# A change to a kernel

A Trainium2 kernel in Tile. Each change is traced through the code before it is run; then its result is given, and at the end why.

## The inputs

From the reference program:

~~~python
D_MODEL = 1024
BATCH = 1
SEQ = 2048
DEPTH = 1
D_INNER = D_MODEL
HEAD_DIM = 64
N_HEADS = D_INNER // HEAD_DIM
N_MIXERS = 2
GRID_W = 64
NA_ROWS = 8
NA_COLS = 16
NA_QBLOCK = 16
NA_KBLOCK = NA_QBLOCK + NA_COLS
DIL_PAIRS = ((128, 1), (512, 4), (2048, 16))
N_DIL_GROUPS = len(DIL_PAIRS)
RMS_EPS = 1e-6
NEG_INF = -1e30
kernel_name = "hybrid_natten_dilated_encoder"
_drawn_inputs = setup_inputs
def setup_inputs(seed: int = 0) -> dict:
    key = jax.random.key(seed)
    ks = jax.random.split(key, 10)
    f32 = jnp.float32
    n_in_a = 4 * D_INNER
    n_in_b = (3 * N_DIL_GROUPS + 1) * D_INNER
    return {
        "x": jax.random.normal(ks[0], (BATCH, SEQ, D_MODEL), f32),
        "norm_0": 1.0 + 0.02 * jax.random.normal(ks[1], (D_MODEL,), f32),
        "w_in_0": jax.random.normal(ks[2], (D_MODEL, n_in_a), f32) * D_MODEL ** -0.5,
        "rpb_0": 0.02 * jax.random.normal(ks[3], (N_HEADS, 2 * NA_ROWS - 1, 2 * NA_COLS - 1), f32),
        "w_out_0": jax.random.normal(ks[4], (D_INNER, D_MODEL), f32) * D_INNER ** -0.5,
        "norm_1": 1.0 + 0.02 * jax.random.normal(ks[5], (D_MODEL,), f32),
        "w_in_1": jax.random.normal(ks[6], (D_MODEL, n_in_b), f32) * D_MODEL ** -0.5,
        "w_out_1": jax.random.normal(ks[7], (D_INNER, D_MODEL), f32) * D_INNER ** -0.5,
        "norm_f": 1.0 + 0.02 * jax.random.normal(ks[8], (D_MODEL,), f32),
    }
def setup_inputs(seed=0):
    import zlib
    import numpy as np
    out = dict(_drawn_inputs(seed))
    spreads = {}
    factors = {'norm_0': 8.0, 'rpb_0': 24.106, 'norm_f': 8.985}
    for name, (base, spread) in spreads.items():
        noise = np.random.default_rng([zlib.crc32(name.encode()), seed]).standard_normal(out[name].shape)
        drawn = base * np.exp(spread * noise) if base else spread * noise
        out[name] = __import__('jax').numpy.asarray(drawn.astype(out[name].dtype))
    for name, factor in factors.items():
        out[name] = (out[name] * factor).astype(out[name].dtype)
    return out
~~~

## The kernel

This version passes the check below.

~~~python
from contextlib import ExitStack
import numpy as np
import concourse.bass as bass
import concourse.tile as tile
from concourse import mybir
from concourse._compat import with_exitstack
from concourse.masks import make_identity
F32 = mybir.dt.float32
F32R = mybir.dt.float32r
BF16 = mybir.dt.bfloat16
I32 = mybir.dt.int32
AF = mybir.ActivationFunctionType
OP = mybir.AluOpType
PSUM = bass.MemoryType.PSUM
DRAM = bass.MemoryType.DRAM
S, D, H, HD = 2048, 1024, 16, 64
ROWS, GW, KH, KW = 32, 64, 8, 16
NK = D // 128
NU = 4 * D // 256
NP = H // 2
RPB_ROWS, RPB_W = 26, 32
EPS = 1e-6
NEG = -1e30
KEY_ROWS = [(0, 11), (4, 19), (12, 27), (20, 32)]
KEY_COLS = [(0, 24), (8, 40), (24, 56), (40, 64)]
ROW_TYPE = [0, 1, 1, 2]
COL_TYPE = [0, 1, 1, 2]
TYPE_ROWS = [(0, 11), (-4, 11), (-4, 8)]
TYPE_COLS = [(0, 24), (-8, 24), (-8, 16)]
MASK_N = [[(u1 - u0) * (v1 - v0) for v0, v1 in TYPE_COLS] for u0, u1 in TYPE_ROWS]
MASK_ALL = sum(sum(n) for n in MASK_N)
KINDS = {"q": 0, "k": 4, "v": 8, "g": 12}
def mask_table():
    out = []
    for t, (u0, u1) in enumerate(TYPE_ROWS):
        T = (0, 1, 3)[t]
        for c, (v0, v1) in enumerate(TYPE_COLS):
            C = (0, 1, 3)[c]
            qr = T * 8 + np.arange(8)[:, None, None, None]
            qc = C * 16 + np.arange(16)[None, :, None, None]
            kr = T * 8 + np.arange(u0, u1)[None, None, :, None]
            kc = C * 16 + np.arange(v0, v1)[None, None, None, :]
            rs = np.clip(qr - KH // 2, 0, ROWS - KH)
            cs = np.clip(qc - KW // 2, 0, GW - KW)
            ok = (kr >= rs) & (kr < rs + KH) & (kc >= cs) & (kc < cs + KW)
            out.append(np.where(ok, 0.0, NEG).astype(np.float32).reshape(128, -1))
    return np.concatenate(out, axis=1)
def blocks(T):
    r0, r1 = KEY_ROWS[T]
    out = []
    for g in range(r0 // 4, (r1 + 3) // 4):
        halves = [h for h in range(2) if abs(2 * T + h - g) <= 1]
        out.append((g, 4 * g - r0, min(4, r1 - 4 * g), halves[0] * 64, len(halves) * 64))
    return out
@with_exitstack
def build(ctx, tc, x, xt, wg, rpb, w_out, n0, nf, masks, out):
    nc = tc.nc
    ctx.enter_context(tc.manual_schedule())
    dram = ctx.enter_context(tc.tile_pool(name="dram", bufs=1, space=DRAM))
    q_hi = [dram.tile([128, S], F32, name=f"q_hi{p}") for p in range(NP)]
    q_lo = [dram.tile([128, S], F32, name=f"q_lo{p}") for p in range(NP)]
    k_hi = [dram.tile([128, S], F32, name=f"k_hi{p}") for p in range(NP)]
    k_lo = [dram.tile([128, S], F32, name=f"k_lo{p}") for p in range(NP)]
    sgd = [dram.tile([128, S], F32, name=f"sgd{p}") for p in range(NP)]
    vd = [dram.tile([2, 4, GW, 8, 128], F32, name=f"vd{u}") for u in range(4)]
    ogd = [dram.tile([128, NP, 512], F32, name=f"ogd{T}") for T in range(4)]
    def pool(name, bufs):
        p = ctx.enter_context(tc.tile_pool(name=name, bufs=bufs))
        return lambda shape, dt, nm: p.tile(shape, dt, name=nm, tag=name)
    one = ctx.enter_context(tc.tile_pool(name="one", bufs=1))
    xs = pool("xs", 32)
    wp = pool("wp", 8)
    raw = pool("raw", 6)
    kp = pool("kp", 4)
    qp = pool("qp", 4)
    vp = pool("vp", 6)
    sp = pool("sp", 2)
    xp = pool("xp", 4)
    pa = pool("pa", 2)
    mp = pool("mp", 8)
    ep = pool("ep", 4)
    ev = pool("ev", 8)
    rbp = pool("rbp", 4)
    dgp = pool("dgp", 1)
    tiny = ctx.enter_context(tc.tile_pool(name="tiny", bufs=6))
    banks = ctx.enter_context(tc.tile_pool(name="banks", bufs=8, space=PSUM))
    def bank(n, name):
        return banks.tile([128, n], F32, name=name, tag="bank")
    ident = one.tile([128, 128], F32, name="ident")
    make_identity(nc, ident)
    ones = one.tile([128, 128], F32, name="ones")
    nc.vector.memset(ones, 1.0)
    mk = one.tile([128, MASK_ALL], BF16, name="mk")
    rt = one.tile([128, 16], F32, name="rt")
    g0 = one.tile([128, NK], F32, name="g0")
    acc = one.tile([128, 512], F32, name="acc")
    nc.sync.dma_start(g0, n0)
    def rsqrt(y, m, n):
        h = tiny.tile([128, 8], I32, name="h")[:, :n]
        a = tiny.tile([128, 8], F32, name="a")[:, :n]
        nc.vector.tensor_scalar(h, m.bitcast(I32), 1, None, op0=OP.arith_shift_right)
        nc.vector.tensor_scalar(y.bitcast(I32), h, -1, 0x5F3759DF, op0=OP.mult, op1=OP.add)
        for _ in range(3):
            nc.vector.tensor_tensor(a, y, y, OP.mult)
            nc.vector.scalar_tensor_tensor(a, a, -0.5, m, op0=OP.mult, op1=OP.mult)
            nc.vector.scalar_tensor_tensor(y, a, 1.5, y, op0=OP.add, op1=OP.mult)
    def load_masks():
        nc.sync.dma_start(mk, masks)
    hh, hl = {}, {}
    rb = {}
    raws, wh, wl = {}, {}, {}
    woh, wol = {}, {}
    def load_item(it):
        kind, a, b = it
        if kind in "tr":
            return
        t = raw([128, 512], F32, "raw")
        raws[it] = t
        if kind in "xs":
            nc.sync.dma_start(t, xt[a * 128:(a + 1) * 128, b * 512:(b + 1) * 512])
        elif kind == "w":
            u = a[0]
            nc.sync.dma_start(t.rearrange("p (k c) -> p k c", c=256), wg[u, :, 2 * b:2 * b + 2, :])
        else:
            nc.sync.dma_start(t, w_out[a * 128:(a + 1) * 128, b * 512:(b + 1) * 512])
    def square(k, t, c):
        if k == 0:
            nc.scalar.activation(acc, t, AF.Square)
        else:
            sq = ev([128, 512], F32, "sq")
            nc.scalar.activation(sq, t, AF.Square)
            (nc.vector if k % 2 or c == 0 else nc.gpsimd).tensor_tensor(acc, acc, sq, OP.add)
    def use_item(it):
        kind, a, b = it
        if kind == "t":
            return stats(b)
        if kind == "r":
            return spread_rstd(b)
        t = raws.pop(it)
        if kind == "x":
            h, l = xs([128, 512], F32R, "hh"), xs([128, 512], F32R, "hl")
            hh[a, b], hl[a, b] = h, l
            nc.scalar.activation(h, t, AF.Copy, scale=g0[:, a:a + 1])
            nc.vector.scalar_tensor_tensor(l, t, g0[:, a:a + 1], h.bitcast(F32), op0=OP.mult, op1=OP.subtract)
            if b < 2:
                square(a, t, b)
        elif kind == "s":
            square(a, t, b)
        elif kind == "w":
            if b % 2 == 0:
                wh[a, b // 2] = wp([128, 4, 256], F32R, "wh")
                wl[a, b // 2] = wp([128, 4, 256], F32R, "wl")
            t = t.rearrange("p (k c) -> p k c", c=256)
            s = slice(b % 2 * 2, b % 2 * 2 + 2)
            h, l = wh[a, b // 2], wl[a, b // 2]
            nc.scalar.activation(h[:, s], t, AF.Copy)
            (nc.gpsimd if b % 2 and state["half"] > 0 else nc.vector).tensor_tensor(l[:, s], t, h[:, s].bitcast(F32), OP.subtract)
        else:
            h, l = xs([128, 512], F32R, "woh"), xs([128, 512], F32R, "wol")
            woh[a, b], wol[a, b] = h, l
            nc.scalar.activation(h, t, AF.Copy)
            (nc.gpsimd if b else nc.vector).tensor_tensor(l, t, h.bitcast(F32), OP.subtract)
    dgs = {}
    def stats(c):
        p = bank(16, "prt")
        for i in range(4):
            nc.tensor.matmul(p[:, i:i + 1], acc[:, i * 128:(i + 1) * 128], ones[:, :1], start=True, stop=True)
        m = tiny.tile([128, 8], F32, name="m")[:, :4]
        nc.vector.tensor_scalar(m, p[:, :4], 1.0 / D, EPS, op0=OP.mult, op1=OP.add)
        rsqrt(rt[:, 4 * c:4 * c + 4], m, 4)
        dg = dgs[c] = dgp([128, 512], F32, "dg")
        for i in range(4):
            nc.vector.tensor_scalar(dg[:, i * 128:(i + 1) * 128], ident, rt[:, 4 * c + i:4 * c + i + 1], None,
                                    op0=OP.mult)
    def spread_rstd(c):
        p = bank(512, "prb")
        nc.tensor.matmul(p, ones, dgs.pop(c), start=True, stop=True)
        rb[c] = rbp([128, 512], F32, "rb")
        nc.scalar.activation(rb[c], p, AF.Copy)
    halves = []
    for ph in range(2):
        cs = (2 * ph, 2 * ph + 1)
        for j in range(4):
            first, last = j == 0, j == 3
            us = [(k, j) for k in "kqvg"]
            groups = [us[:2], us[2:3], us[3:]] if first else ([us[:1], us[1:2], us[2:]] if last else [[u] for u in us])
            for g in groups:
                for c in cs:
                    halves += [(k, j, ph, c) for k, j in g]
    last_use = {}
    for n, (k, j, ph, c) in enumerate(halves):
        last_use["w", (KINDS[k] + j, ph)] = n
        last_use["x", c] = n
    end = len(halves)
    extra = {("q", 1, 1): [("s", b, 2) for b in range(NK)],
             ("v", 1, 1): [("t", 0, 2)],
             ("g", 1, 1): [("r", 0, 2)],
             ("k", 2, 1): [("s", b, 3) for b in range(NK)],
             ("q", 2, 1): [("t", 0, 3)],
             ("v", 2, 1): [("r", 0, 3)]}
    items, seen = [], set()
    for n, (k, j, ph, c) in enumerate(halves):
        a = (KINDS[k] + j, ph)
        wi = [("w", a, b) for b in range(4)] if a not in seen else []
        xi = [("x", b, c) for b in range(NK)] if c not in seen else []
        seen |= {a, c}
        if n == 0:
            for b in range(4):
                items += [wi[b], xi[2 * b], xi[2 * b + 1]]
        else:
            items += [("t", 0, 0)] if c == 1 and xi else []
            items += xi + wi if ph else wi + xi
            if n == 4:
                items += [("t", 0, 1)]
        if ph == 0 and (k, j, c) in extra:
            items += extra[k, j, c]
    items += [("o", a, b) for b in range(2) for a in range(NK)]
    AHEAD = 5
    state = dict(used=0, loaded=0, half=-1, done_halves=0)
    def may_use(it):
        kind, a, b = it
        d = state["done_halves"]
        if kind == "w":
            live = {i[1] for i in items[:state["used"]] if i[0] == "w" and last_use["w", i[1]] >= d}
            return a in live or len(live) < 2
        if kind == "x":
            return sum(last_use["x", i] >= d for i in {i[2] for i in items[:state["used"]] if i[0] == "x"} - {b}) < 2
        if kind == "o":
            return last_use["x", 2 + b] < d
        return True
    def load_ahead():
        while state["loaded"] < min(len(items), state["used"] + AHEAD):
            load_item(items[state["loaded"]])
            state["loaded"] += 1
    def consume(n):
        for _ in range(n):
            load_ahead()
            if state["used"] == len(items) or not may_use(items[state["used"]]):
                return
            it = items[state["used"]]
            state["used"] += 1
            use_item(it)
    def need(it):
        while it in items[state["used"]:]:
            before = state["used"]
            consume(1)
            assert state["used"] > before, (it, items[state["used"]])
    def tiled(t):
        return t.rearrange("p (r C c) -> p C r c", r=8, c=16)
    def blocked(t):
        return t.rearrange("p (C r c) -> p C r c", r=8, c=16)
    pending = []
    clock = [0.0]
    later = []
    def store(key, lag, f):
        n = len(later)
        while n and later[n - 1][0] > clock[0] + lag:
            n -= 1
        later.insert(n, (clock[0] + lag, key, f))
    def due(n):
        clock[0] += n
        while later and later[0][0] <= clock[0]:
            later.pop(0)[2]()
    written = set()
    def must(*keys):
        assert all(k in written for k in keys), keys
        for n in range(len(later) - 1, -1, -1):
            if later[n][1] in keys:
                for _ in range(n + 1):
                    later.pop(0)[2]()
                break
    def flush(c):
        if c not in rb:
            spread_rstd(c)
        while pending:
            pending.pop(0)()
    def evac(kind, hp, c, p):
        while sum(e[1][0] in "kqg" for e in later) > 1:
            later.pop(0)[2]()
        s = slice(c * 512, c * 512 + 512)
        tmp = ev([128, 512], F32, "tmp")
        if kind == "k":
            nc.vector.tensor_tensor(tmp, p, rb[c], OP.mult)
        else:
            nc.vector.tensor_tensor(blocked(tmp), tiled(p), tiled(rb[c]), OP.mult)
        if kind == "g":
            sg = ev([128, 512], F32, "sg")
            nc.scalar.activation(sg, tmp, AF.Tanh, scale=0.5)
            nc.vector.scalar_tensor_tensor(sg, sg, 1.0, tmp, op0=OP.add, op1=OP.mult)
            written.add(("g", hp, c))
            store(("g", hp, c), 12, lambda: nc.sync.dma_start(sgd[hp][:, s], sg))
            return
        hi = ev([128, 512], F32R, "hi")
        lo = ev([128, 512], F32R, "lo")
        if kind == "q":
            nc.scalar.activation(hi, tmp, AF.Copy, scale=HD ** -0.5)
            nc.vector.scalar_tensor_tensor(lo, tmp, HD ** -0.5, hi.bitcast(F32), op0=OP.mult, op1=OP.subtract)
        else:
            nc.scalar.activation(hi, tmp, AF.Copy)
            nc.gpsimd.tensor_tensor(lo, tmp, hi.bitcast(F32), OP.subtract)
        dh, dl = (q_hi, q_lo) if kind == "q" else (k_hi, k_lo)
        written.add((kind, hp, c))
        store((kind, hp, c), 12, lambda: (nc.sync.dma_start(dh[hp][:, s], hi.bitcast(F32)),
                                          nc.sync.dma_start(dl[hp][:, s], lo.bitcast(F32))))
    def group(w, a, c):
        p = bank(512, "pp")
        cols = slice(a * 128, a * 128 + 128)
        for k in range(NK):
            if k in (3, 6):
                consume(1)
            nc.tensor.matmul(p, wh[w, k // 4][:, k % 4, cols], hh[k, c], start=(k == 0), stop=False)
            yield 1
            nc.tensor.matmul(p, wh[w, k // 4][:, k % 4, cols], hl[k, c], start=False, stop=False)
            yield 1
            nc.tensor.matmul(p, wl[w, k // 4][:, k % 4, cols], hh[k, c], start=False, stop=(k == NK - 1))
            yield 1
        return p
    def group_v(w, t):
        c, o = divmod(t, 4)
        o = slice(o * 128, o * 128 + 128)
        p = bank(256, "pv")
        for k in range(NK):
            h, l = wh[w, k // 4][:, k % 4], wl[w, k // 4][:, k % 4]
            nc.tensor.matmul(p, hh[k, c][:, o], h, start=(k == 0), stop=False)
            yield 0.53
            nc.tensor.matmul(p, hh[k, c][:, o], l, start=False, stop=False)
            yield 0.53
            nc.tensor.matmul(p, hl[k, c][:, o], h, start=False, stop=(k == NK - 1))
            yield 0.53
        v = ev([128, 256], F32, "v")
        nc.scalar.activation(v, p, AF.Copy, scale=rt[:, t:t + 1])
        dst = vd[w[0] - 8].rearrange("h r c g d -> g (r c) h d")[t // 2, t % 2 * 128:t % 2 * 128 + 128]
        written.add(("v", w[0] - 8, t))
        store(("v", w[0] - 8, t), 8, lambda: nc.sync.dma_start(dst, v.rearrange("p (h d) -> p h d", h=2)))
    def first_groups(w):
        ps = [bank(512, "pp") for _ in range(2)]
        for k in range(NK):
            need(("x", k, 0))
            need(("w", w, k // 2))
            for a, p in enumerate(ps):
                cols = slice(a * 128, a * 128 + 128)
                h, l = wh[w, k // 4][:, k % 4, cols], wl[w, k // 4][:, k % 4, cols]
                nc.tensor.matmul(p, h, hh[k, 0], start=(k == 0), stop=False)
                nc.tensor.matmul(p, h, hl[k, 0], start=False, stop=False)
                nc.tensor.matmul(p, l, hh[k, 0], start=False, stop=(k == NK - 1))
        return ps
    def projections():
        for n, (kind, j, ph, c) in enumerate(halves):
            state["half"] = n
            w = (KINDS[kind] + j, ph)
            if n == 0:
                for a, p in enumerate(first_groups(w)):
                    pending.append(lambda a=a, p=p: evac("k", a, 0, p))
                yield 1
            elif kind == "v":
                for i in range(4):
                    consume(2)
                    for b in range(4):
                        need(("w", w, b))
                    yield from group_v(w, 4 * c + i)
            else:
                for a in range(2):
                    if n == len(halves) - 1:
                        load_og(0) if a == 0 else split_og(0)
                    consume(2 if n < 4 else 1)
                    for b in range(4):
                        need(("w", w, b))
                    for k in range(NK):
                        need(("x", k, c))
                    p = yield from group(w, a, c)
                    pending.append(lambda kind=kind, hp=2 * j + a, c=c, p=p: evac(kind, hp, c, p))
                    if n == 1 and not a:
                        need(("t", 0, 0))
                    if n == 3 and not a:
                        need(("t", 0, 1))
                    if n > 3 or n and a and n != 2:
                        flush(c)
            state["done_halves"] = n + 1
    KT, VT, QT, EM, SG, E = {}, {}, {}, {}, {}, {}
    OG = {}
    order = [(p, 0) for p in range(NP)]
    order += [(p, T) for p in range(6) for T in (1, 2, 3)]
    order += [(p, T) for T in (1, 2, 3) for p in (6, 7)]
    pairs = [(p, T, (h, h + 1)) for p, T in order for h in (0, 2)]
    N = len(pairs)
    def width(C):
        return KEY_COLS[C][1] - KEY_COLS[C][0]
    def load_qk(p, T):
        r0, r1 = KEY_ROWS[T]
        n = (r1 - r0) * GW
        must(*[("k", p, c) for c in range(r0 // 8, (r1 + 7) // 8)], ("q", p, T))
        KT[p, T] = []
        for src in (k_hi, k_lo):
            t = kp([128, 960], F32R, "kt")
            KT[p, T].append(t.rearrange("p (r c) -> p r c", c=GW))
            nc.sync.dma_start(t[:, :n].bitcast(F32), src[p][:, r0 * GW:r1 * GW])
        QT[p, T] = []
        for src in (q_hi, q_lo):
            t = qp([128, 512], F32R, "qt")
            QT[p, T].append(t)
            nc.sync.dma_start(t.bitcast(F32), src[p][:, T * 512:T * 512 + 512])
    def load_v(p, T, C):
        r0, r1 = KEY_ROWS[T]
        g0_, g1_ = r0 // 4, (r1 + 3) // 4
        c0, c1 = KEY_COLS[C]
        must(*[("v", p // 2, t) for t in range(r0 // 2, 2 * g1_)])
        t = vp([128, 4, 128], F32, "vt")
        VT[p, T, C] = t
        src = vd[p // 2][p % 2].rearrange("r c g d -> r c (g d)")
        nc.sync.dma_start(t[:4 * (c1 - c0), :g1_ - g0_].rearrange("p g d -> p (g d)"),
                          src[:, c0:c1, g0_ * 128:g1_ * 128])
    def load_sg(p, T):
        must(("g", p, T))
        SG[p, T] = sp([128, 512], F32, "sgt")
        nc.sync.dma_start(SG[p, T], sgd[p][:, T * 512:T * 512 + 512])
    def load_e(p):
        for s in range(2):
            t = ep([128, 480], F32, "e")
            E[p, s] = t.rearrange("p (u v) -> p u v", v=32)
            nc.sync.dma_start(t, rpb[2 * p + s])
    def bias(p, ty, cty):
        m0 = sum(sum(n) for n in MASK_N[:ty]) + sum(MASK_N[ty][:cty])
        (u0, u1), (v0, v1) = TYPE_ROWS[ty], TYPE_COLS[cty]
        n = MASK_N[ty][cty]
        sh = lambda a: a.rearrange("p (u v) -> p u v", v=v1 - v0)
        for s in range(2):
            t = mp([128, 480], F32, "em")[:, :n]
            EM[p, ty, cty, s] = t
            (nc.vector if s else nc.gpsimd).tensor_tensor(
                sh(t), E[p, s][:, u0 + 4:u1 + 4, v0 + 8:v1 + 8], sh(mk[:, m0:m0 + n]), OP.add)
    X, PT, O, ST = {}, {}, {}, {}
    def scores(i):
        p, T, cs = pairs[i]
        kh, kl = KT[p, T]
        qh, ql = QT[p, T]
        r0, r1 = KEY_ROWS[T]
        got = []
        for C in cs:
            c0, c1 = KEY_COLS[C]
            qs = slice(C * 128, C * 128 + 128)
            pst = [bank((r1 - r0) * (c1 - c0), f"s{s}") for s in range(2)]
            for m, (qq, kk) in enumerate(((qh, kh), (qh, kl), (ql, kh))):
                for s in range(2):
                    a = slice(s * 64, s * 64 + 64)
                    nc.tensor.matmul(pst[s], qq[a, qs], kk[a, :r1 - r0, c0:c1], start=(m == 0), stop=(m == 2))
            got.append((C, pst))
        for C, pst in got:
            n = (r1 - r0) * width(C)
            ST[i, C] = st = tiny.tile([128, 6], F32, name="st")
            X[i, C] = [xp([128, 480], F32, f"x{s}")[:, :n] for s in range(2)]
            for s in range(2):
                nc.vector.tensor_tensor_reduce(X[i, C][s], pst[s], EM[p, ROW_TYPE[T], COL_TYPE[C], s], -1.0, 1e38,
                                               OP.add, OP.min, st[:, s:s + 1])
            for s in range(2):
                nc.scalar.activation(X[i, C][s], X[i, C][s], AF.Exp, bias=st[:, s:s + 1], scale=-1.0,
                                     accum_out=st[:, 2 + s:3 + s])
    def normalise(i):
        for C in pairs[i][2]:
            st = ST.pop((i, C))
            nc.vector.reciprocal(st[:, 4:6], st[:, 2:4])
            for s in range(2):
                nc.gpsimd.tensor_scalar(X[i, C][s], X[i, C][s], st[:, 4 + s:5 + s], 0.5, op0=OP.mult, op1=OP.mult)
    def turn(dst, i, C, s, blk, q0, nq):
        g, lr, nr = blk[:3]
        w = width(C)
        nc.tensor.transpose(dst[:nr * w], X[i, C][s][q0:q0 + nq, lr * w:(lr + nr) * w],
                            ident[q0:q0 + nq, q0:q0 + nq])
    def split(T):
        bl = blocks(T)
        return [b for b in bl if b[4] == 128], [b for b in bl if b[4] == 64]
    def turns(i):
        p, T, cs = pairs[i]
        full, part = split(T)
        halves_ = [full + [b for b in part if b[3] == 64 * h] for h in range(2)]
        for C in cs:
            t = PT[i, C] = pa([128, 768], F32, "pta")
            slots = t.rearrange("p (n h q) -> p h n q", h=2, q=64)
            ph = [bank(384, f"ph{h}") for h in range(2)]
            for j in range(3):
                for s in range(2):
                    for h in range(2):
                        if j < len(halves_[h]):
                            o = j * 128 + s * 64
                            turn(ph[h][:, o:o + 64], i, C, s, halves_[h][j], 64 * h, 64)
            for h in range(2):
                four = sum(b[2] == 4 for b in halves_[h])
                k = 4 * width(C)
                put = (lambda o, i_: nc.scalar.activation(o, i_, AF.Copy)) if h else nc.vector.tensor_copy
                put(slots[:k, h, :2 * four], ph[h][:k, :128 * four].rearrange("p (n q) -> p n q", q=64))
                if four < len(halves_[h]):
                    k = halves_[h][four][2] * width(C)
                    put(slots[:k, h, 2 * four:2 * four + 2],
                        ph[h][:k, 128 * four:128 * four + 128].rearrange("p (n q) -> p n q", q=64))
    def values(i):
        p, T, cs = pairs[i]
        full, part = split(T)
        if cs[0] == 0:
            O[p, T] = bank(512, "o")
        o = O[p, T]
        g0_ = KEY_ROWS[T][0] // 4
        vt = {C: VT.pop((p, T, C)) for C in cs}
        for C in cs:
            X.pop((i, C))
        def product(C, s, blk, t, at, first, last):
            g, lr, nr, q0, nq = blk
            k = nr * width(C)
            nc.tensor.matmul(o[s * 64:s * 64 + 64, C * 128 + q0:C * 128 + q0 + nq],
                             vt[C][:k, g - g0_, s * 64:s * 64 + 64], t[:k, at:at + nq],
                             start=first, stop=last, skip_group_check=True)
        for C in cs:
            for b, blk in enumerate(full):
                for s in range(2):
                    product(C, s, blk, PT[i, C], b * 256 + s * 128, b == 0, False)
            for h, blk in enumerate(part):
                for s in range(2):
                    product(C, s, blk, PT[i, C], 512 + s * 128 + blk[3], False, h == len(part) - 1)
            del PT[i, C]
        if cs[1] == 3:
            og = ev([128, 512], F32, "og")
            nc.vector.tensor_tensor(og, o, SG.pop((p, T)), OP.mult)
            written.add(("og", p, T))
            store(("og", p, T), 8, lambda: nc.sync.dma_start(ogd[T][:, p], og))
    late = {}
    def late_loads():
        nfb = [ev([128, 512], F32, "nfb") for _ in range(2)]
        for j in range(2):
            nc.sync.dma_start(nfb[j], bass.AP(tensor=nf.tensor, offset=nf.offset + 512 * j,
                                              ap=[[0, 128], [1, 512]]))
        late["nf"] = nfb
    RES, G = {}, {}
    tiles = S // 128
    def og_ready(n):
        return n < tiles and all(("og", p, n // 4) in written for p in range(NP))
    def load_og(n):
        T, i = divmod(n, 4)
        must(*[("og", p, T) for p in range(NP)])
        G[n] = t = wp([128, NK, 128], F32, "ograw")
        nc.sync.dma_start(t, ogd[T][:, :, i * 128:i * 128 + 128])
    def load_res(n):
        RES[n] = [raw([128, 512], F32, "xr") for _ in range(2)]
        for j in range(2):
            nc.sync.dma_start(RES[n][j], x[n * 128:n * 128 + 128, 512 * j:512 * j + 512])
    def split_og(n):
        t = G[n]
        h, l = wp([128, NK, 128], F32R, "gh"), wp([128, NK, 128], F32R, "gl")
        for j in range(2):
            s = slice(4 * j, 4 * j + 4)
            nc.scalar.activation(h[:, s], t[:, s], AF.Copy)
            nc.vector.tensor_tensor(l[:, s], t[:, s], h[:, s].bitcast(F32), OP.subtract)
        G[n] = (h, l)
    def finish(n, ps):
        xr = RES.pop(n)
        y = [ev([128, 512], F32, "y") for _ in range(2)]
        st = tiny.tile([128, 8], F32, name="st3")
        for j in range(2):
            nc.vector.tensor_tensor(y[j], ps[j], xr[j], OP.add)
            nc.scalar.activation(xr[j], y[j], AF.Square, accum_out=st[:, j:j + 1])
        def root():
            nc.vector.tensor_tensor(st[:, 2:3], st[:, 0:1], st[:, 1:2], OP.add)
            nc.vector.tensor_scalar(st[:, 3:4], st[:, 2:3], 1.0 / D, EPS, op0=OP.mult, op1=OP.add)
            rsqrt(st[:, 4:5], st[:, 3:4], 1)
        def scale():
            nc.vector.scalar_tensor_tensor(y[0], y[0], st[:, 4:5], late["nf"][0], op0=OP.mult, op1=OP.mult)
            nc.scalar.activation(y[1], y[1], AF.Copy, scale=st[:, 4:5])
            nc.gpsimd.tensor_tensor(y[1], y[1], late["nf"][1], OP.mult)
        def send():
            for j in range(2):
                nc.sync.dma_start(out[n * 128:n * 128 + 128, 512 * j:512 * j + 512], y[j])
        store(("y", n), 8, root)
        store(("y", n), 12, scale)
        store(("y", n), 26, send)
    def outputs():
        ready = dict(loaded=1, split=1)
        def ahead(n):
            while ready["loaded"] <= min(n + 2, tiles - 1) and og_ready(ready["loaded"]):
                load_og(ready["loaded"])
                load_res(ready["loaded"])
                ready["loaded"] += 1
        for n in range(tiles):
            while n >= ready["loaded"]:
                ahead(n)
                if n >= ready["loaded"]:
                    yield None
            while n >= ready["split"]:
                split_og(ready["split"])
                ready["split"] += 1
            ahead(n)
            gh, gl = G.pop(n)
            ps = []
            for j in range(2):
                p = bank(512, "po")
                ps.append(p)
                for k in range(NK):
                    while (k, j) not in woh:
                        consume(1)
                    if n < 2 and k % 2 == 0:
                        consume(1)
                    nc.tensor.matmul(p, gh[:, k], woh[k, j], start=(k == 0), stop=False)
                    yield 1
                    nc.tensor.matmul(p, gl[:, k], woh[k, j], start=False, stop=False)
                    yield 1
                    nc.tensor.matmul(p, gh[:, k], wol[k, j], start=False, stop=(k == NK - 1))
                    yield 1
                if j == 0 and ready["split"] == n + 1 and n + 1 < ready["loaded"]:
                    split_og(n + 1)
                    ready["split"] += 1
                    if n == 0:
                        load_res(0)
                        late_loads()
            finish(n, ps)
    z = ev([128, 512], BF16, "z")
    nc.gpsimd.memset(z, 0.0)
    zp = bank(512, "zp")
    for _ in range(10):
        nc.tensor.matmul(zp, z[:, :128], z, start=True, stop=True)
    weight = {k: 96 if k != "v" else 24 * 8 * 0.53 for k in "kqvg"}
    quad = sum(weight.values())
    amount = [quad / 4] * 16 + [quad / 12] * 36 + [34.0] * 6 + [46.0] * (N + 1 - 58)
    fill = projections()
    outs = outputs()
    credit = [0.0]
    alive = [True]
    def feed(n):
        credit[0] += n
        while credit[0] > 0:
            if alive[0]:
                got = next(fill, None)
                if got is None:
                    alive[0] = False
                    continue
            else:
                got = next(outs, None)
                if got is None:
                    due(credit[0])
                    credit[0] = 0.0
                    return
            credit[0] -= got
            due(got)
    feed(1)
    load_masks()
    while state["half"] < 8:
        feed(12)
    def prepare(i):
        p, T, cs = pairs[i]
        m = i // 2
        nx = order[m + 1] if m + 1 < len(order) else None
        ty = ROW_TYPE[T]
        if cs[0] == 0:
            for key in [key for key in EM if key[:2] != (p, ty)]:
                del EM[key]
            bias(p, ty, 2) if (p, ty, 2, 0) not in EM else None
            for C in cs:
                load_v(p, T, C)
            if nx:
                load_qk(*nx)
                if nx[0] != p:
                    load_e(nx[0])
        else:
            for C in cs:
                load_v(p, T, C)
            load_sg(p, T)
            if nx and (nx[0], ROW_TYPE[nx[1]]) != (p, ty):
                for s in range(2):
                    del EM[p, ty, 0, s]
                for cty in (0, 1):
                    bias(nx[0], ROW_TYPE[nx[1]], cty)
    load_e(0)
    load_qk(0, 0)
    for cty in (0, 1):
        bias(0, 0, cty)
    for i in range(N + 1):
        a = amount[i]
        feed(a * 0.45)
        if i:
            normalise(i - 1)
        if i < N:
            prepare(i)
        feed(a * 0.55)
        if i:
            turns(i - 1)
        if i < N:
            scores(i)
        if i:
            values(i - 1)
    while next(outs, 0) != 0:
        due(1)
    due(1e9)
def kernel(**inputs):
    import concourse.bacc as _bacc
    import ml_dtypes
    from concourse.bass_utils import run_bass_kernel_spmd as _run
    x = np.asarray(inputs["x"]).reshape(S, D)
    xp = x.reshape(4, 8, 4, 16, D).transpose(0, 2, 1, 3, 4).reshape(S, D)
    pad = np.zeros((H, RPB_ROWS, RPB_W), np.asarray(inputs["rpb_0"]).dtype)
    pad[:, 6:6 + 2 * KH - 1, :2 * KW - 1] = np.asarray(inputs["rpb_0"])
    pad = pad.reshape(H, -1)
    spread = np.stack([pad[:, (9 - r) * RPB_W + 7 - c:][:, :480] for r in range(8) for c in range(16)], axis=1)
    arrays = {
        "x": np.ascontiguousarray(xp),
        "xt": np.ascontiguousarray(x.T),
        "wg": np.ascontiguousarray(np.asarray(inputs["w_in_0"]).reshape(NK, 128, NU, 256).transpose(2, 1, 0, 3)),
        "rpb": np.ascontiguousarray(spread),
        "w_out": np.ascontiguousarray(np.asarray(inputs["w_out_0"])),
        "n0": np.ascontiguousarray(np.asarray(inputs["norm_0"]).reshape(NK, 128).T),
        "nf": np.ascontiguousarray(np.asarray(inputs["norm_f"])),
        "masks": mask_table().astype(ml_dtypes.bfloat16),
    }
    nc = _bacc.Bacc("TRN2", target_bir_lowering=False, num_devices=1, dynamic_dma_scratch_size=2048)
    args = [nc.dram_tensor(f"in_{n}_dram", a.shape, mybir.dt.from_np(a.dtype), kind="ExternalInput").ap()
            for n, a in arrays.items()]
    args.append(nc.dram_tensor("out_0_dram", (S, D), F32, kind="ExternalOutput").ap())
    with tile.TileContext(nc) as tc:
        build(tc, *args)
    r = _run(nc, [{f"in_{n}_dram": a for n, a in arrays.items()}], core_ids=[0])
    y = r.results[0]["out_0_dram"].reshape(4, 4, 8, 16, D).transpose(0, 2, 1, 3, 4)
    return np.ascontiguousarray(y).reshape(1, S, D)
~~~

## The check

Each version is built for the chip and then run in the instruction-level simulator with its race detector on. The run must end, and the outputs must be finite and agree with the reference within bounds. A version can fail by a data race, a semaphore race, a deadlock, NaN or inf, wrong values, a read of memory that it has not written, or a refusal by the build. The simulator fills memory that was never written with NaN and refuses most reads of bytes that still belong to an earlier tile. Tile gives a tile its slot at its first write; tiles of one tag take their slots in the order in which the code first writes them, while other ready work may be reordered; a deadlock over slots is found when the kernel is built.

## Change 1, to the kernel above

~~~diff
--- before.py
+++ after.py
@@ -21,6 +21,7 @@
 RPB_ROWS, RPB_W = 26, 32
 EPS = 1e-6
 NEG = -1e30
+XS = 38
 KEY_ROWS = [(0, 11), (4, 19), (12, 27), (20, 32)]
 KEY_COLS = [(0, 24), (8, 40), (24, 56), (40, 64)]
 ROW_TYPE = [0, 1, 1, 2]
@@ -53,7 +54,7 @@
         out.append((g, 4 * g - r0, min(4, r1 - 4 * g), halves[0] * 64, len(halves) * 64))
     return out
 @with_exitstack
-def build(ctx, tc, x, xt, wg, rpb, w_out, n0, nf, masks, out):
+def build(ctx, tc, x, xt, xn, wg, rpb, w_out, n0, nf, masks, out):
     nc = tc.nc
     ctx.enter_context(tc.manual_schedule())
     dram = ctx.enter_context(tc.tile_pool(name="dram", bufs=1, space=DRAM))
@@ -68,9 +69,9 @@
         p = ctx.enter_context(tc.tile_pool(name=name, bufs=bufs))
         return lambda shape, dt, nm: p.tile(shape, dt, name=nm, tag=name)
     one = ctx.enter_context(tc.tile_pool(name="one", bufs=1))
-    xs = pool("xs", 32)
+    xs = pool("xs", XS)
     wp = pool("wp", 8)
-    raw = pool("raw", 6)
+    xrp = pool("xrp", 4)
     kp = pool("kp", 4)
     qp = pool("qp", 4)
     vp = pool("vp", 6)
@@ -80,8 +81,7 @@
     mp = pool("mp", 8)
     ep = pool("ep", 4)
     ev = pool("ev", 8)
-    rbp = pool("rbp", 4)
-    dgp = pool("dgp", 1)
+    rbp = pool("rbp", 3)
     tiny = ctx.enter_context(tc.tile_pool(name="tiny", bufs=6))
     banks = ctx.enter_context(tc.tile_pool(name="banks", bufs=8, space=PSUM))
     def bank(n, name):
@@ -93,7 +93,7 @@
     mk = one.tile([128, MASK_ALL], BF16, name="mk")
     rt = one.tile([128, 16], F32, name="rt")
     g0 = one.tile([128, NK], F32, name="g0")
-    acc = one.tile([128, 512], F32, name="acc")
+    ss = one.tile([128, 32], F32, name="ss")
     nc.sync.dma_start(g0, n0)
     def rsqrt(y, m, n):
         h = tiny.tile([128, 8], I32, name="h")[:, :n]
@@ -108,28 +108,22 @@
         nc.sync.dma_start(mk, masks)
     hh, hl = {}, {}
     rb = {}
-    raws, wh, wl = {}, {}, {}
+    wh, wl, raws = {}, {}, {}
     woh, wol = {}, {}
     def load_item(it):
         kind, a, b = it
         if kind in "tr":
             return
-        t = raw([128, 512], F32, "raw")
-        raws[it] = t
-        if kind in "xs":
+        t = raws[it] = (xrp if kind == "s" else xs)([128, 512], F32, "raw")
+        if kind == "s":
+            nc.sync.dma_start(t, xn[(4 * b + a // 2) * 128:(4 * b + a // 2) * 128 + 128,
+                                    a % 2 * 512:a % 2 * 512 + 512])
+        elif kind == "x":
             nc.sync.dma_start(t, xt[a * 128:(a + 1) * 128, b * 512:(b + 1) * 512])
         elif kind == "w":
-            u = a[0]
-            nc.sync.dma_start(t.rearrange("p (k c) -> p k c", c=256), wg[u, :, 2 * b:2 * b + 2, :])
+            nc.sync.dma_start(t.rearrange("p (k c) -> p k c", c=256), wg[a[0], :, 2 * b:2 * b + 2, :])
         else:
             nc.sync.dma_start(t, w_out[a * 128:(a + 1) * 128, b * 512:(b + 1) * 512])
-    def square(k, t, c):
-        if k == 0:
-            nc.scalar.activation(acc, t, AF.Square)
-        else:
-            sq = ev([128, 512], F32, "sq")
-            nc.scalar.activation(sq, t, AF.Square)
-            (nc.vector if k % 2 or c == 0 else nc.gpsimd).tensor_tensor(acc, acc, sq, OP.add)
     def use_item(it):
         kind, a, b = it
         if kind == "t":
@@ -137,15 +131,13 @@
         if kind == "r":
             return spread_rstd(b)
         t = raws.pop(it)
-        if kind == "x":
+        if kind == "s":
+            nc.scalar.activation(t, t, AF.Square, accum_out=ss[:, 8 * b + a:8 * b + a + 1])
+        elif kind == "x":
             h, l = xs([128, 512], F32R, "hh"), xs([128, 512], F32R, "hl")
             hh[a, b], hl[a, b] = h, l
             nc.scalar.activation(h, t, AF.Copy, scale=g0[:, a:a + 1])
             nc.vector.scalar_tensor_tensor(l, t, g0[:, a:a + 1], h.bitcast(F32), op0=OP.mult, op1=OP.subtract)
-            if b < 2:
-                square(a, t, b)
-        elif kind == "s":
-            square(a, t, b)
         elif kind == "w":
             if b % 2 == 0:
                 wh[a, b // 2] = wp([128, 4, 256], F32R, "wh")
@@ -154,7 +146,8 @@
             s = slice(b % 2 * 2, b % 2 * 2 + 2)
             h, l = wh[a, b // 2], wl[a, b // 2]
             nc.scalar.activation(h[:, s], t, AF.Copy)
-            (nc.gpsimd if b % 2 and state["half"] > 0 else nc.vector).tensor_tensor(l[:, s], t, h[:, s].bitcast(F32), OP.subtract)
+            (nc.gpsimd if b % 2 and state["half"] > 1 else nc.vector).tensor_tensor(
+                l[:, s], t, h[:, s].bitcast(F32), OP.subtract)
         else:
             h, l = xs([128, 512], F32R, "woh"), xs([128, 512], F32R, "wol")
             woh[a, b], wol[a, b] = h, l
@@ -162,13 +155,12 @@
             (nc.gpsimd if b else nc.vector).tensor_tensor(l, t, h.bitcast(F32), OP.subtract)
     dgs = {}
     def stats(c):
-        p = bank(16, "prt")
-        for i in range(4):
-            nc.tensor.matmul(p[:, i:i + 1], acc[:, i * 128:(i + 1) * 128], ones[:, :1], start=True, stop=True)
         m = tiny.tile([128, 8], F32, name="m")[:, :4]
-        nc.vector.tensor_scalar(m, p[:, :4], 1.0 / D, EPS, op0=OP.mult, op1=OP.add)
+        pair = ss[:, 8 * c:8 * c + 8].rearrange("p (t j) -> p t j", j=2)
+        nc.vector.tensor_tensor(m, pair[:, :, 0], pair[:, :, 1], OP.add)
+        nc.vector.tensor_scalar(m, m, 1.0 / D, EPS, op0=OP.mult, op1=OP.add)
         rsqrt(rt[:, 4 * c:4 * c + 4], m, 4)
-        dg = dgs[c] = dgp([128, 512], F32, "dg")
+        dg = dgs[c] = ev([128, 512], F32, "dg")
         for i in range(4):
             nc.vector.tensor_scalar(dg[:, i * 128:(i + 1) * 128], ident, rt[:, 4 * c + i:4 * c + i + 1], None,
                                     op0=OP.mult)
@@ -192,12 +184,14 @@
         last_use["w", (KINDS[k] + j, ph)] = n
         last_use["x", c] = n
     end = len(halves)
-    extra = {("q", 1, 1): [("s", b, 2) for b in range(NK)],
-             ("v", 1, 1): [("t", 0, 2)],
-             ("g", 1, 1): [("r", 0, 2)],
-             ("k", 2, 1): [("s", b, 3) for b in range(NK)],
-             ("q", 2, 1): [("t", 0, 3)],
-             ("v", 2, 1): [("r", 0, 3)]}
+    sums = lambda c: [("s", b, c) for b in range(NK)]
+    extra = {2: sums(0) + [("t", 0, 0)],
+             4: sums(1) + [("t", 0, 1)],
+             8: sums(2) + [("t", 0, 2)],
+             12: [("r", 0, 2)],
+             18: sums(3),
+             32: [("t", 0, 3)],
+             33: [("r", 0, 3)]}
     items, seen = [], set()
     for n, (k, j, ph, c) in enumerate(halves):
         a = (KINDS[k] + j, ph)
@@ -205,37 +199,41 @@
         xi = [("x", b, c) for b in range(NK)] if c not in seen else []
         seen |= {a, c}
         if n == 0:
+            wq = (KINDS["q"], 0)
+            seen |= {wq}
             for b in range(4):
-                items += [wi[b], xi[2 * b], xi[2 * b + 1]]
+                items += [wi[b], xi[2 * b], xi[2 * b + 1], ("w", wq, b)]
         else:
-            items += [("t", 0, 0)] if c == 1 and xi else []
             items += xi + wi if ph else wi + xi
-            if n == 4:
-                items += [("t", 0, 1)]
-        if ph == 0 and (k, j, c) in extra:
-            items += extra[k, j, c]
+        items += extra.get(n, [])
     items += [("o", a, b) for b in range(2) for a in range(NK)]
-    AHEAD = 5
     state = dict(used=0, loaded=0, half=-1, done_halves=0)
+    def live_x():
+        return [i for i in items[:state["loaded"]] if i[0] == "x" and last_use["x", i[2]] >= state["done_halves"]]
+    def may_load(it):
+        kind, a, b = it
+        if kind in "tr":
+            return True
+        if kind == "s":
+            return sum(i[0] == "s" for i in raws) < 4
+        kept = 2 * (len(live_x()) + sum(i[0] == "o" for i in items[:state["loaded"]]))
+        return kept + (2 if kind in "xo" else 0) + sum(i[0] != "s" for i in raws) < XS
     def may_use(it):
         kind, a, b = it
         d = state["done_halves"]
         if kind == "w":
             live = {i[1] for i in items[:state["used"]] if i[0] == "w" and last_use["w", i[1]] >= d}
             return a in live or len(live) < 2
-        if kind == "x":
-            return sum(last_use["x", i] >= d for i in {i[2] for i in items[:state["used"]] if i[0] == "x"} - {b}) < 2
-        if kind == "o":
-            return last_use["x", 2 + b] < d
-        return True
+        return kind != "r" or b < 3 or last_use["x", 0] < d
     def load_ahead():
-        while state["loaded"] < min(len(items), state["used"] + AHEAD):
+        reach = 30 if state["half"] < 1 else 10
+        while state["loaded"] < min(len(items), state["used"] + reach) and may_load(items[state["loaded"]]):
             load_item(items[state["loaded"]])
             state["loaded"] += 1
     def consume(n):
         for _ in range(n):
             load_ahead()
-            if state["used"] == len(items) or not may_use(items[state["used"]]):
+            if state["used"] >= state["loaded"] or not may_use(items[state["used"]]):
                 return
             it = items[state["used"]]
             state["used"] += 1
@@ -272,8 +270,8 @@
     def flush(c):
         if c not in rb:
             spread_rstd(c)
-        while pending:
-            pending.pop(0)()
+        while pending and pending[0][0] == c:
+            pending.pop(0)[1]()
     def evac(kind, hp, c, p):
         while sum(e[1][0] in "kqg" for e in later) > 1:
             later.pop(0)[2]()
@@ -332,13 +330,14 @@
         dst = vd[w[0] - 8].rearrange("h r c g d -> g (r c) h d")[t // 2, t % 2 * 128:t % 2 * 128 + 128]
         written.add(("v", w[0] - 8, t))
         store(("v", w[0] - 8, t), 8, lambda: nc.sync.dma_start(dst, v.rearrange("p (h d) -> p h d", h=2)))
-    def first_groups(w):
-        ps = [bank(512, "pp") for _ in range(2)]
+    def first_groups():
+        ws = [(KINDS[k], 0) for k in "kq"]
+        ps = [bank(512, "pp") for _ in range(4)]
         for k in range(NK):
-            need(("x", k, 0))
-            need(("w", w, k // 2))
-            for a, p in enumerate(ps):
-                cols = slice(a * 128, a * 128 + 128)
+            for n, p in enumerate(ps):
+                w, cols = ws[n // 2], slice(n % 2 * 128, n % 2 * 128 + 128)
+                need(("x", k, 0))
+                need(("w", w, k // 2))
                 h, l = wh[w, k // 4][:, k % 4, cols], wl[w, k // 4][:, k % 4, cols]
                 nc.tensor.matmul(p, h, hh[k, 0], start=(k == 0), stop=False)
                 nc.tensor.matmul(p, h, hl[k, 0], start=False, stop=False)
@@ -349,31 +348,40 @@
             state["half"] = n
             w = (KINDS[kind] + j, ph)
             if n == 0:
-                for a, p in enumerate(first_groups(w)):
-                    pending.append(lambda a=a, p=p: evac("k", a, 0, p))
+                for a, p in enumerate(first_groups()):
+                    pending.append((0, lambda a=a, p=p: evac("kq"[a // 2], a % 2, 0, p)))
                 yield 1
+            elif n == 1:
+                pass
             elif kind == "v":
                 for i in range(4):
                     consume(2)
                     for b in range(4):
                         need(("w", w, b))
                     yield from group_v(w, 4 * c + i)
+                    if n == 4 and i == 1:
+                        need(("t", 0, 1))
+                        flush(1)
             else:
                 for a in range(2):
                     if n == len(halves) - 1:
-                        load_og(0) if a == 0 else split_og(0)
+                        if a == 0:
+                            load_og(0)
+                        else:
+                            split_og(0)
+                            load_res(0)
+                            load_nf()
                     consume(2 if n < 4 else 1)
                     for b in range(4):
                         need(("w", w, b))
                     for k in range(NK):
                         need(("x", k, c))
                     p = yield from group(w, a, c)
-                    pending.append(lambda kind=kind, hp=2 * j + a, c=c, p=p: evac(kind, hp, c, p))
-                    if n == 1 and not a:
+                    pending.append((c, lambda kind=kind, hp=2 * j + a, c=c, p=p: evac(kind, hp, c, p)))
+                    if n == 3 and not a:
                         need(("t", 0, 0))
-                    if n == 3 and not a:
-                        need(("t", 0, 1))
-                    if n > 3 or n and a and n != 2:
+                        flush(0)
+                    if n > 3:
                         flush(c)
             state["done_halves"] = n + 1
     KT, VT, QT, EM, SG, E = {}, {}, {}, {}, {}, {}
@@ -519,15 +527,14 @@
             og = ev([128, 512], F32, "og")
             nc.vector.tensor_tensor(og, o, SG.pop((p, T)), OP.mult)
             written.add(("og", p, T))
-            store(("og", p, T), 8, lambda: nc.sync.dma_start(ogd[T][:, p], og))
-    late = {}
-    def late_loads():
-        nfb = [ev([128, 512], F32, "nfb") for _ in range(2)]
+            store(("og", p, T), 3, lambda: nc.sync.dma_start(ogd[T][:, p], og))
+    RES, G = {}, {}
+    nfb = []
+    def load_nf():
         for j in range(2):
-            nc.sync.dma_start(nfb[j], bass.AP(tensor=nf.tensor, offset=nf.offset + 512 * j,
-                                              ap=[[0, 128], [1, 512]]))
-        late["nf"] = nfb
-    RES, G = {}, {}
+            t = rbp([128, 512], F32, "nfb")
+            nfb.append(t)
+            nc.sync.dma_start(t, bass.AP(tensor=nf.tensor, offset=nf.offset + 512 * j, ap=[[0, 128], [1, 512]]))
     tiles = S // 128
     def og_ready(n):
         return n < tiles and all(("og", p, n // 4) in written for p in range(NP))
@@ -537,7 +544,7 @@
         G[n] = t = wp([128, NK, 128], F32, "ograw")
         nc.sync.dma_start(t, ogd[T][:, :, i * 128:i * 128 + 128])
     def load_res(n):
-        RES[n] = [raw([128, 512], F32, "xr") for _ in range(2)]
+        RES[n] = [xrp([128, 512], F32, "xr") for _ in range(2)]
         for j in range(2):
             nc.sync.dma_start(RES[n][j], x[n * 128:n * 128 + 128, 512 * j:512 * j + 512])
     def split_og(n):
@@ -560,23 +567,25 @@
             nc.vector.tensor_scalar(st[:, 3:4], st[:, 2:3], 1.0 / D, EPS, op0=OP.mult, op1=OP.add)
             rsqrt(st[:, 4:5], st[:, 3:4], 1)
         def scale():
-            nc.vector.scalar_tensor_tensor(y[0], y[0], st[:, 4:5], late["nf"][0], op0=OP.mult, op1=OP.mult)
+            nc.vector.scalar_tensor_tensor(y[0], y[0], st[:, 4:5], nfb[0], op0=OP.mult, op1=OP.mult)
             nc.scalar.activation(y[1], y[1], AF.Copy, scale=st[:, 4:5])
-            nc.gpsimd.tensor_tensor(y[1], y[1], late["nf"][1], OP.mult)
+            nc.gpsimd.tensor_tensor(y[1], y[1], nfb[1], OP.mult)
         def send():
             for j in range(2):
                 nc.sync.dma_start(out[n * 128:n * 128 + 128, 512 * j:512 * j + 512], y[j])
         store(("y", n), 8, root)
         store(("y", n), 12, scale)
         store(("y", n), 26, send)
+    ready = dict(loaded=1, split=1, now=0)
+    def ahead(n):
+        while ready["loaded"] <= min(n + 2, tiles - 1) and og_ready(ready["loaded"]):
+            load_og(ready["loaded"])
+            if ready["loaded"] == n + 1:
+                load_res(n + 1)
+            ready["loaded"] += 1
     def outputs():
-        ready = dict(loaded=1, split=1)
-        def ahead(n):
-            while ready["loaded"] <= min(n + 2, tiles - 1) and og_ready(ready["loaded"]):
-                load_og(ready["loaded"])
-                load_res(ready["loaded"])
-                ready["loaded"] += 1
         for n in range(tiles):
+            ready["now"] = n
             while n >= ready["loaded"]:
                 ahead(n)
                 if n >= ready["loaded"]:
@@ -584,6 +593,8 @@
             while n >= ready["split"]:
                 split_og(ready["split"])
                 ready["split"] += 1
+            if n not in RES:
+                load_res(n)
             ahead(n)
             gh, gl = G.pop(n)
             ps = []
@@ -604,9 +615,6 @@
                 if j == 0 and ready["split"] == n + 1 and n + 1 < ready["loaded"]:
                     split_og(n + 1)
                     ready["split"] += 1
-                    if n == 0:
-                        load_res(0)
-                        late_loads()
             finish(n, ps)
     z = ev([128, 512], BF16, "z")
     nc.gpsimd.memset(z, 0.0)
@@ -615,7 +623,7 @@
         nc.tensor.matmul(zp, z[:, :128], z, start=True, stop=True)
     weight = {k: 96 if k != "v" else 24 * 8 * 0.53 for k in "kqvg"}
     quad = sum(weight.values())
-    amount = [quad / 4] * 16 + [quad / 12] * 36 + [34.0] * 6 + [46.0] * (N + 1 - 58)
+    amount = [quad / 4] * 16 + [quad / 12] * 36 + [31.0] * 5 + [47.0] * (N + 1 - 57)
     fill = projections()
     outs = outputs()
     credit = [0.0]
@@ -637,6 +645,8 @@
             credit[0] -= got
             due(got)
     feed(1)
+    while state["half"] < 5:
+        feed(12)
     load_masks()
     while state["half"] < 8:
         feed(12)
@@ -682,6 +692,8 @@
             scores(i)
         if i:
             values(i - 1)
+        if not alive[0]:
+            ahead(ready["now"])
     while next(outs, 0) != 0:
         due(1)
     due(1e9)
@@ -698,6 +710,7 @@
     arrays = {
         "x": np.ascontiguousarray(xp),
         "xt": np.ascontiguousarray(x.T),
+        "xn": np.ascontiguousarray(x),
         "wg": np.ascontiguousarray(np.asarray(inputs["w_in_0"]).reshape(NK, 128, NU, 256).transpose(2, 1, 0, 3)),
         "rpb": np.ascontiguousarray(spread),
         "w_out": np.ascontiguousarray(np.asarray(inputs["w_out_0"])),
~~~

### Trace

1. Hunks in order.
- `XS = 38`; `build` gains `xn`, and `arrays` gains `"xn"` between `"xt"` and `"wg"`.
- Pools: `xs` 32→38 slots, `raw` 6 gone, `xrp` 4 new, `rbp` 4→3, `dgp` gone, `acc` (2048 B) gone, `ss` (128 B) new.
- `load_item`/`use_item`: x, w and o raws now come from tag `xs`; s raws come from `xrp`. Squares go through `accum_out` into `ss`.
- `stats`: no PSUM bank; `dg` moves to `ev`.
- `items`, `extra`, `may_load`, `may_use`, `load_ahead`, `consume`: a new order and new limits.
- `flush`, `first_groups`, `projections`: four banks at the start, half 1 empty, pending entries keyed by c.
- Tail: `nfb` in `rbp`, `xr` in `xrp`, `ready`/`ahead` hoisted, og lag 8→3, amounts changed, masks loaded later.

2. Space, per partition.
- Pools: xs 38·2048=77824, wp 32768, xrp 8192, kp 15360, qp 8192, vp 12288, sp 4096, xp 7680, pa 6144, mp 15360, ep 7680, ev 16384, rbp 6144. These sum to 218112.
- `one`: ident 512, ones 512, mk 3040·2=6080, rt 64, g0 32, ss 128, together 7328. `tiny`: five names × 6 × 32 = 960.
- Total 226400. The Trainium skill gives 224 KiB = 229376 active; less `dynamic_dma_scratch_size=2048` that is about 227,200, leaving about 800 B. The old layout sums to 224224, 2176 less. It fits narrowly on these numbers.

3. Sums of squares. Item ("s", a, c) reads xn rows (4c+a//2)·128 and column half a%2, and writes `ss` column 8c+a. `pair[:, t, j]` is column 8c+2t+j, the same index. The last, c=3 a=7, is column 31 of 32. `xt` is x.T in the same token order, so `rt[:, 4c+i]` still belongs to token tile 4c+i. The add takes two SBUF operands on the same partitions, which is legal. All eight s items precede their t in `items`, so every column read has a writer. The argument order x, xt, xn, wg, rpb matches the dict.

4. Item list. n=0: four rounds of wk, x, x, wq (16 items). `seen |= {wq}` stops a second wq at n=1. n=2: 8 x of c=1, 8 s, t0. n=4: wv, s, t1. n=8: w, s, t2. n=12: w, r2. n=18: w, s of c=3. n=32: 8 x of c=2, w, t3. n=33: w, r3. n=34: 8 x of c=3. The key `("w", wq, b)` matches `a=(KINDS[k]+j, ph)` = (0,0) for q, so `last_use` holds it.

5. Can `xs` run out of slots in code order? `may_load` counts two tiles for each live x or loaded o, plus raws. After the 16 first loads: 16+16=32. The first c=1 x: 16+2+16=34<38, loaded, 35 reserved. The second: 18+2+17=37, loaded, 38 reserved. The third is refused until three raws are used. An x keeps its pair reserved from load, so `hh` and `hl` always find slots while their raw is still held. With c=0 and c=1 live, kept is 32, leaving six w raws. c=2 loads only from d=30, when `last_use["x", 0]`=29 is dead and its matmuls are emitted. For the last o: 30+2+raws<38 allows five raws. No allocation waits on a reader later in the code.

6. Can `need` fail its assert, or `while (k, j) not in woh` spin? With no raws the limit is 32<38 for w, and x or o reach at most 30+2. For w, two weights may be live: v at n=4 may be used from d=3 (k dead after 2), while q and v fill all eight `wp` slots. At n=32, v and g of j=3 ended at 30 and 31. r3 requires 29<d, true by n=33. At most four s raws wait, and each use frees one. Progress holds at each point.

7. PSUM banks at the start. `first_groups` takes 4, half 2 takes 2 more, half 3 a=0 one more: 7 pending. `need(("t", 0, 0))` takes no bank now. `flush(0)` takes `prb`, the 8th; `zp` has ended by then. `pending[0][0] == c` drains exactly the four c=0 entries, leaving 3. Half 3 a=1 makes 4, then `pv` 5. `flush(1)` after i=1 of half 4 takes `prb` and drains the rest. v of c=0 reads rt 0..3, written in half 3; v of c=1 runs in half 5, after t1. The labels `"kq"[a // 2], a % 2` agree with `ws[n // 2]` and the column choice.

8. `ev` with `dg` held from t2 to r2. Before an evac at most one kqg store remains (2 tiles); a v store may remain (lag 8 against 12.72 per group), one og, one dg, then tmp, hi, lo: 2+1+1+1+3=8 of 8. For an og allocation: 4+1+1+1=7. The `sq` and `nfb` tiles have left this tag. It is tight but bounded.

9. `rbp`: rb0, rb1, rb2. r3 waits for d≥30, after `flush(0)` of half 29. At n=63 a=1 `load_nf` takes the slots of rb1 (ended at 31) and rb2 (its last evac flushed at 61), while rb3 remains. Three slots suffice. `nfb` is written before the first `scale` reads it.

10. Tail. n=63: g weights 4, ograw, gh, gl = 7 of 8 `wp`. In `outputs`, gh, gl of n, gh, gl of n+1 and one ograw of n+2 make at most 5. `ahead(0)` loads res 1 beside res 0: 4 of 4 `xrp`; og 2 brings no res, and `if n not in RES` supplies it at n=2. If the generator waits at n=loaded, a hoisted `ahead(n)` gives res n+1, then res n follows: 4. Earlier xr tiles had their last access in `finish`. `load_og` calls `must`, so an og DMA is emitted before its read. Could a `y` be sent before it is scaled? `must` pops from the front, keeping root, scale, send in order.

11. Attention pacing. Half 1 loses 48 units, a multiple of the 12 fed, so the position at half 8 is unchanged and the `must` asserts see the same progress. Amounts: 16+36+5+8=65=N+1. `mk` is loaded before the first `bias`.

12. Weighing. The riskiest access is the mixed `xs` tag, closed by `return kept + (2 if kind in "xo" else 0) + sum(i[0] != "s" for i in raws) < XS`. The remaining doubts are the roughly 800 B of space and the full `ev` count. No fault was found, so the forecast is a pass.

Verdict before the run: it passes the check (chance of passing: 85 in 100).

### Result

The version passed the check. It also gave the right result on a Trainium2 chip.

## Why change 1 passed

A near version deadlocked:

~~~text
DeadlockException: Deadlock detected!
Tile rb_2071 (needed by I-2072, InstActivation from kernel.py::171) is waiting for a slot of tag 'rbp' of pool 'rbp' (bufs=3); all of that tag's slots are held by rb_1175, rb_558, rb_731.
If the tiles on a line above must be live at the same time, raise bufs= for their tag or give some of them another tag.
  line 725, in kernel: with tile.TileContext(nc) as tc:
~~~

From that version to this one:

~~~diff
--- before.py
+++ after.py
@@ -189,8 +189,8 @@
              4: sums(1) + [("t", 0, 1)],
              8: sums(2) + [("t", 0, 2)],
-             9: [("r", 0, 2)],
-             12: sums(3),
-             14: [("t", 0, 3)],
-             16: [("r", 0, 3)]}
+             12: [("r", 0, 2)],
+             18: sums(3),
+             32: [("t", 0, 3)],
+             33: [("r", 0, 3)]}
     items, seen = [], set()
     for n, (k, j, ph, c) in enumerate(halves):
@@ -225,5 +225,5 @@
             live = {i[1] for i in items[:state["used"]] if i[0] == "w" and last_use["w", i[1]] >= d}
             return a in live or len(live) < 2
-        return True
+        return kind != "r" or b < 3 or last_use["x", 0] < d
     def load_ahead():
         reach = 30 if state["half"] < 1 else 10
~~~

The easiest break is the fourth reciprocal-norm tile. The change cuts `rbp = pool("rbp", 4)` to 3, and rb0, rb1 and rb2 occupy the three slots. rb0 is read by every k, q and g `evac` of c=0, the last flushed in half 29. rb3 can take a slot only after the last reader of one of these three tiles, and rb0's last reader is the earliest of the three in code order.

The near version had `16: [("r", 0, 3)]` and `return True`, so `spread_rstd(3)` was emitted with thirteen halves or more still to come before rb0's last read. The message shows it: `rb_2071`, needed by I-2072, an InstActivation, waits for 'rbp' (bufs=3), all slots held by three earlier `rb` tiles. The code makes only four `rb` tiles, so these are c=0, 1 and 2, and `rb_2071` is c=3. The message gives the slot rule; the code gives the count.

Here `33: [("r", 0, 3)]` puts r3 behind all eight c=2 x items, and `last_use["x", 0] < d` demands d≥30. By the counts in `may_load`, only two of those x items can load before c=0 is dead, so the new place alone seems sufficient (not run). The gate with r3 left at 16 would block the items behind it (not run). In the earlier passing kernel four `rbp` slots protected the early r3.

The trace in hindsight. Step 9 decided it: three `rbp` slots, rb0 ending in half 29, r3 held until d≥30.

Step 5, "c=2 loads only from d=30", is false. With c=0 and c=1 live, 32+2+0=34 and 34+2+1=37 are both below 38, so two c=2 tiles can load from half 28; the third, at least 36+2+0=38 even with both raws used, cannot. The slots still suffice. Step 6, "x or o reach at most 30+2", is false for the same reason: with no raws those two x items reach 32+2 and 34+2. Both are below 38, and no c=2 x is needed before half 32, so progress still holds.

Step 10, "at most 5", is false. While `split_og(n + 1)` runs, gh and gl of n, ograw n+1, ograw n+2 and the new gh and gl make 6 of 8.

The pass settles the doubts of step 12 on the roughly 800 B and the full `ev` tag: the build found room and no slot cycle. The chip run also gave the right result.

To carry over. When a change cuts a tag's slots below its number of tiles in a kernel under `manual_schedule`, find which of the tiles holding the slots has the earliest last reader in code order (here rb0, in half 29), and check that the first write of the next tile comes after that reader in code order, through both the item's place and any gate on it.
